# A change to a kernel

A Trainium2 kernel in raw Bass. Each change is traced through the code before it is run; then its result is given, and at the end why.

## The inputs

From the reference program:

~~~python
D_MODEL = 1024
BATCH = 1
SEQ = 512
DEPTH = 1
MEM_LEN = 256
MLA_HEADS = 8
MLA_Q_RANK = 384
MLA_KV_RANK = 128
MLA_NOPE = 64
MLA_ROPE = 32
MLA_V = 64
Q_BLOCK = 128
RET_HEADS = 4
RET_DK = 64
RET_DV = 128
RET_CHUNK = 128
X_HEADS = 4
X_DH = 128
N_BRANCH = 3
PEER_HEADS = 8
PEER_N_KEYS = 128
PEER_N_EXPERTS = PEER_N_KEYS * PEER_N_KEYS
PEER_TOPK = 16
PEER_DQ = 256
PEER_DHALF = PEER_DQ // 2
PEER_TOKEN_BLOCK = 128
ROPE_BASE = 10000.0
EPS = 1e-6
IN_SPLITS = (MLA_Q_RANK, MLA_KV_RANK, MLA_ROPE,
             RET_HEADS * RET_DK, RET_HEADS * RET_DK, RET_HEADS * RET_DV, RET_HEADS * RET_DV,
             X_HEADS * X_DH, N_BRANCH * D_MODEL)
IN_COLS = sum(IN_SPLITS)
kernel_name = "hybrid_mla_retention_memxattn_peer"
~~~

The reference program's inputs, by name, type and shape:

~~~text
x: float32 [1, 512, 1024]
mem: float32 [1, 256, 1024]
positions: int32 [1, 512]
attn_norm_g: float32 [1, 1024]
w_in: float32 [1, 1024, 5664]
mla_q_norm_g: float32 [1, 384]
w_uq: float32 [1, 384, 768]
mla_kv_norm_g: float32 [1, 128]
w_ukv: float32 [1, 128, 1024]
mla_qn_g: float32 [1, 96]
mla_kn_g: float32 [1, 96]
w_o_mla: float32 [1, 512, 1024]
ret_gn_g: float32 [1, 4, 128]
w_o_ret: float32 [1, 512, 1024]
mem_norm_g: float32 [1, 1024]
w_mem_kv: float32 [1, 1024, 1024]
x_qn_g: float32 [1, 128]
x_kn_g: float32 [1, 128]
w_o_cross: float32 [1, 512, 1024]
w_out: float32 [1, 1024, 1024]
ffn_norm_g: float32 [1, 1024]
peer_w_q: float32 [1, 1024, 2048]
peer_keys: float32 [1, 8, 2, 128, 128]
peer_u: float32 [1, 16384, 1024]
peer_v: float32 [1, 16384, 1024]
~~~

## The kernel

This version passes the check below. Parts that the changes do not touch are left out, as marked.

~~~python
from contextlib import ExitStack
import numpy as np
import concourse.bass as bass
from concourse import mybir
F32 = mybir.dt.float32
I32 = mybir.dt.int32
U32 = mybir.dt.uint32
ALU = mybir.AluOpType
ACT = mybir.ActivationFunctionType
AX = mybir.AxisListType
P = 128
D = 1024
S = 512
M = 256
T = S // P
KD = D // P
HA, NOPE, ROPE, VD = 8, 64, 32, 64
QK = NOPE + ROPE
QR, KVR = 384, 128
HR, RK, RV = 4, 64, 128
HX, XD = 4, 128
HP, NK, TOP = 8, 128, 16
EPS = 1e-6
SPLITS = (QR, KVR, ROPE, HR * RK, HR * RK, HR * RV, HR * RV, HX * XD, 3 * D)
OFF = [sum(SPLITS[:i]) for i in range(len(SPLITS))]
(C_Q, C_KV, C_KR, R_Q, R_K, R_V, R_G, X_Q, GATES) = OFF
COLS = sum(SPLITS)
CHUNKS = 12
CW = COLS // CHUNKS
EARLY = 6
LATE = ((CHUNKS - 2, 1), (CHUNKS - 2, 2), (CHUNKS - 2, 3), (CHUNKS - 1, 1), (CHUNKS - 1, 2), (CHUNKS - 1, 3))
UNITS = [(c, t) for c in range(EARLY, CHUNKS) for t in range(T) if (c, t) not in LATE] + list(LATE)
FIRST_LATE = len(UNITS) - len(LATE)
SLOT = KD * 512
NEG = -1e30
ATT_SCALE = QK ** -0.5
MEM_SCALE = XD ** -0.5
RING = 4
GAIN_LOADS, CONSTANT_LOADS = 5, 7
TWO_PI = 6.283185307179586
# ... lines 41 to 43 left out
PI_LOW = 3.1415925
ROUND = 12582912.0
GELU_A, GELU_B = 0.7978845608028654, 0.044715
K_ID = 0
K_DECAY = K_ID + P
K_XI = K_DECAY + HR * P
K_ZETA = K_XI + HR * P
K_IOTA = K_ZETA + HR
K_INV = K_IOTA + TOP
K_END = K_INV + 48
FRONT_USES = ([("cT", 4), ("xqT", 5), ("q0", 2), ("q1", 3), ("kv0", 2), ("kv1", 3),
# ... lines 55 to 62 left out
SETUP_USES = {2: EARLY, 3: EARLY, 4: EARLY, 5: EARLY, 6: 4, 7: 4}
BANK, ORDER, PER_BANK = {}, {}, {b: 0 for b in SETUP_USES}
# ... lines 65 to 67 left out
EVENTS = {"c_stats": 6, "c_rstd": 1, "c_normed": 6, "r_roped": 1, "kz": 1, "rg_tanh": 1,
          "qk_roped": 1, "ro_stats": 4, "ro_done": 1, "p_exp": HA, "gate_tanh": 3, "merged": 1, "mem_max": 2,
          "f_stats": 1, "f_rstd": 1, "xn_scaled": 1, "xn_done": 1, "best_sub": 1, "best_exp": 1, "handed": 1, "handed_rest": 1}
LAST_PRODUCT = ["kv1", "y0b", "y1b", "y2b", "ha", "hb", "pq0", "pq1", "pq2", "pq3"]
CHUNKS_PER_TILE = len(LAST_PRODUCT)
KEPT = HP - 2
DVE_LINKS = 150
PEER_LINKS = HP * 3
STEPS = (["stats", "latent_rstd", "latent_scale", "turn_latents", "turn_ret", "q_proj", "kv_proj", "ret_scores",
# ... lines 77 to 81 left out
         + ["top3", "choice3", "place3"])
STEP = {name: i for i, name in enumerate(STEPS)}
QUANTUM = 2
QUANTA = (HP - 1) * TOP // QUANTUM
WEIGHTS = [1.8 if i >= STEP["query1"] else 1.0 for i in range(len(STEPS))]
PLACE = [sum(WEIGHTS[:i]) / (sum(WEIGHTS) + 1) for i in range(len(STEPS))]
UNITS_AFTER = {"stats": 2, "latent_rstd": 1, "latent_scale": 1, "kv_proj": 1, "ret_scores": 1, "qk_stats": 1,
               "ret_out": 1, "qk_norm": 1, "qk_rope": 1, **{f"att{i}": 1 for i in range(HA - 1)}, "att_out": 1,
               "score3": 2, "top3": 4}
assert sum(UNITS_AFTER.values()) == len(UNITS)
def build(nc, a, out):
    with ExitStack() as ctx:
        def sb(name, shape, dt=F32):
            return ctx.enter_context(nc.sbuf_tensor(name, shape, dt))
        def sem(name):
            return ctx.enter_context(nc.semaphore(name))
        wring = sb("wring", [P, 2, SLOT])
        ub = sb("ub", [P, RING, D])
        vb = sb("vb", [P, RING, D])
        pa = sb("pa", [P, GATES])
# ... lines 102 to 109 left out
        work = sb("work", [P, 4096])
# ... lines 111 to 141 left out
        ps = [ctx.enter_context(nc.psum_tensor(f"bank{b}", [P, 512], F32)) for b in range(8)]
        proj = nc.dram_tensor("proj_scratch", (S, COLS), F32, kind="Internal").ap()
# ... lines 144 to 152 left out
        scores = work[:, 0:2048].rearrange("p (h n) -> p h n", n=NK)
        cand = work[:, 2048:4096].rearrange("p (h n) -> p h n", n=TOP * TOP)
        hot = work[:, 0:2048].rearrange("p (h k j) -> p h k j", k=TOP, j=TOP)
        kTh = kT[:, :].rearrange("p (h s) -> p h s", s=S)
        memT = kT[:, 0:KD * M].rearrange("p (k m) -> p k m", m=M)
        memN = kT[:, KD * M:KD * M + 2 * D].rearrange("p (m d) -> p m d", d=D)
        xT = ub[:, :, :].rearrange("p r d -> p (r d)").rearrange("p (k s) -> p k s", s=S)
        stage = vb[:, :, :].rearrange("p r d -> p (r d)")[:, 0:2 * T * CW].rearrange("p (b t n) -> p b t n", b=2, t=T)
        pqT, cT, res = ssb, oT, merged
        rqT, rkT = mT[0:RK, 0:HR, :], mT[0:RK, HR:2 * HR, :]
        inner = merged[:, 0:HR * P].rearrange("p (h n) -> p h n", n=P)
        rxT = merged[0:RK, HR * P:2 * HR * P].rearrange("p (h n) -> p h n", n=P)
        rstd_x, rstd_m, c_st, qk_st = small[:, 0:4], small[:, 4:6], small[:, 8:14], small[:, 16:32]
        ro_st, f_st, mem_st, l_att = small[:, 32:36], small[:, 36:37], small[:, 40:42], small[:, 48:56]
# ... lines 167 to 174 left out
        w_in = [sem("weights_in_0"), sem("weights_in_1")]
        full = {b: sem(f"psum_full_{b}") for b in SETUP_USES}
        drained = {b: sem(f"psum_drained_{b}") for b in SETUP_USES}
        ev = {n: sem("ev_" + n) for n in EVENTS}
        s_parked = [sem("stage_parked_0"), sem("stage_parked_1")]
        s_pa, s_gt, s_h, s_mask = sem("projection_in"), sem("gates_in"), sem("residual_in"), sem("mask_in")
        s_sums, s_rope = sem("setup_sums"), sem("setup_rope")
        s_rstd, s_angles, s_mem_g, s_mem_keys = sem("setup_rstd"), sem("setup_angles"), sem("setup_mem_gain"), sem("memory_keys")
        s_x_g, s_ready = sem("setup_x_gain"), sem("setup_ready")
        units_done, unit_drained = sem("gate_units_done"), [sem("gate_unit_drained_0"), sem("gate_unit_drained_1")]
        dve_chain, act_chain = sem("dve_chain"), sem("act_chain")
        peer_chain = sem("peer_chain")
        u_in = [sem(f"u_in_{r}") for r in range(RING)]
        v_in = [sem(f"v_in_{r}") for r in range(RING)]
        dots, gelu_in, gelu_tanh = sem("dots_done"), sem("gelu_in"), sem("gelu_tanh")
        s_wts, s_diag, v_used = sem("weights_ready"), sem("diag_ready"), sem("v_used")
        s_taken, s_out = sem("sum_taken"), sem("out_stored")
        FULL = {name: full[b] for name, b in BANK.items()}
        DRAINED = {name: drained[b] for name, b in BANK.items()}
        def bank_free(name, t):
            return DRAINED[name], SETUP_USES[BANK[name]] + t * PER_BANK[BANK[name]] + ORDER[name]
        def computed(name, t):
            return FULL[name], SETUP_USES[BANK[name]] + t * PER_BANK[BANK[name]] + ORDER[name] + 1
        def in_sbuf(name, t):
            return DRAINED[name], SETUP_USES[BANK[name]] + t * PER_BANK[BANK[name]] + ORDER[name] + 1
        def event(name, t, k=None):
            return ev[name], t * EVENTS[name] + (EVENTS[name] if k is None else k)
        def key_tiles(t):
            return 1 if isinstance(t, int) else T
        def units_before(c):
            return sum(1 for chunk, _ in UNITS[:FIRST_LATE] if chunk < c)
        block = ctx.enter_context(nc.Block())
        @block.sync
        def _(sp):
            def w_in_chunk(i, b):
                if isinstance(i, int):
                    sp.wait_ge(full[7], 2 * b + 1)
                else:
                    sp.wait_ge(full[5], 2 * i + b - 1)
                    sp.nop(nofuse=True)
                sp.dma_start(wring[:, b, 0:KD * CW].rearrange("p (k n) -> p k n", n=CW),
                             a["w_in"][2 * i + b] if isinstance(i, int) else
                             a["w_in"][bass.ds(2 * i + b, 1), :, :, :].rearrange("o p k n -> p (o k) n"))\
                    .then_inc(w_in[b], 16)
            def gate_chunk(c, late=False):
                if late:
                    sp.wait_ge(*computed(("pq2", "pq3")[c % 2], 0))
                elif c == EARLY:
                    sp.wait_ge(full[5], EARLY)
                elif c == EARLY + 1:
                    sp.wait_ge(*computed("kv1", 0))
                else:
                    sp.wait_ge(units_done, units_before(c - 1))
                b = c % 2 if late else (c + 1) % 2
                sp.dma_start(wring[:, b, 0:KD * CW].rearrange("p (k n) -> p k n", n=CW), a["w_in"][c])\
                    .then_inc(w_in[b], 16)
            def park(i, b):
                for t in range(T):
                    sp.wait_ge(drained[2 + t], 2 * i + b + 1)
                sp.nop(nofuse=True)
                sp.dma_start(proj[:, bass.ds((2 * i + b) * CW, CW)].rearrange("(t p) n -> p t n", p=P),
                             stage[:, b, :, :]).then_inc(s_parked[b], 16)
            def park_gates(c, late=False):
                n = len(UNITS) if late and c == CHUNKS - 1 else FIRST_LATE + len(LATE) // 2 if late else units_before(c + 1)
                sp.wait_ge(unit_drained[0], (n + 1) // 2)
                sp.wait_ge(unit_drained[1], n // 2)
                t0, t1 = (1, T) if late else (0, 1) if (c, 1) in LATE else (0, T)
                sp.dma_start(proj[t0 * P:t1 * P, c * CW:(c + 1) * CW].rearrange("(t p) n -> p t n", p=P),
                             stage[:, c % 2, t0:t1, :]).then_inc(s_parked[c % 2], 16)
            for k, (name, n) in enumerate((("attn_norm_g", KD), ("mem_norm_g", KD), ("mla_q_norm_g", 3),
                                           ("mla_kv_norm_g", 1), ("x_qn_g", 1))):
                at = (0, KD, 2 * KD, 2 * KD + 3, 2 * KD + 4)[k]
                sp.dma_start(gcols[:, at:at + n], a[name]).then_inc(s_gains, 16)
            sp.dma_start(memT, a["memT"].rearrange("(k p) m -> p k m", p=P)).then_inc(s_memT, 16)
            for b in range(2):
                sp.dma_start(wring[:, b, :].rearrange("p (k n) -> p k n", n=512),
                             a["w_mem_kv"].rearrange("o (k p) n -> p (o k) n", p=P)[:, :, b * 512:b * 512 + 512])\
                    .then_inc(w_in[b], 16)
                if b:
                    continue
# ... lines 255 to 257 left out
                for dst, name in ((grow[:, :], "ffn_norm_g"), (gnrow[:, :], "ret_gn_g"), (qkrow[:, 0, :], "mla_qn_g"),
                                  (qkrow[:, 1, :], "mla_kn_g"), (mkrow[:, :], "x_kn_g")):
                    src = a[name]
                    if name == "ret_gn_g":
                        src = src.rearrange("o h d -> o (h d)")
                    sp.dma_start(dst, src.broadcast_to((P, src.shape[1]))).then_inc(s_const, 16)
            sp.dma_start(hx[:, :, :], a["x"].rearrange("o (t p) d -> p (o t) d", p=P)).then_inc(s_x, 16)
            sp.dma_start(xT, a["xT"].rearrange("(k p) s -> p k s", p=P)).then_inc(s_xT, 16)
            w_in_chunk(0, 0)
            sp.dma_start(keysT[:, :, :], a["keysT"]).then_inc(s_keys, 16)
# ... lines 268 to 272 left out
            def chunk_sources():
                for name in ("w_o_mla", "w_o_ret", "w_o_cross"):
                    yield a[name].rearrange("o (k p) n -> p (o k) n", p=P), 1024, 4
                w_out = a["w_out"].rearrange("o (k p) n -> p (o k) n", p=P)
                for c in range(2):
                    yield w_out[:, :, c * 512:c * 512 + 512], 512, 8
                w_q = a["peer_w_q"].rearrange("o (k p) n -> p (o k) n", p=P)
                for c in range(4):
                    yield w_q[:, :, c * 512:c * 512 + 512], 512, 8
            def weights(t, c):
                b = c % 2
                if c >= 2:
                    sp.wait_ge(*computed(LAST_PRODUCT[c - 2], t))
                else:
                    sp.wait_ge(*computed(LAST_PRODUCT[c - 2], t - 1))
                sp.nop(nofuse=True)
                load_weights(c)
            def load_weights(c):
                b = c % 2
                if c == 0:
                    sp.dma_start(wring[:, b, 0:3 * HA * QK].rearrange("p (k n) -> p k n", n=HA * QK),
                                 a["w_uq"].rearrange("o (k p) n -> p (o k) n", p=P)).then_inc(w_in[b], 16)
                    sp.dma_start(wring[:, b, 2304:2304 + 1024], a["w_ukv"].rearrange("o p n -> (o p) n"))\
                        .then_inc(w_in[b], 16)
                else:
                    src, n, k = list(chunk_sources())[c - 1]
                    sp.dma_start(wring[:, b, :].rearrange("p (k n) -> p k n", n=n), src).then_inc(w_in[b], 16)
            def front(t):
                rows = bass.ds(t * P, P)
                sp.wait_ge(*event("ro_done", t - 1))
                sp.nop(nofuse=True)
                sp.dma_start(pa[:, :], proj[rows, 0:GATES]).then_inc(s_pa, 16)
                sp.wait_ge(*in_sbuf(f"s{HA - 1}", t - 1))
                sp.nop(nofuse=True)
                sp.dma_start(mask[:, :], a["mask"][rows, :]).then_inc(s_mask, 16)
                sp.wait_ge(*event("handed_rest", t - 1))
                sp.nop(nofuse=True)
                sp.dma_start(h_next, a["x"].rearrange("o s d -> (o s) d")[rows, :]).then_inc(s_h, 16)
                weights(t, 0)
                weights(t, 1)
                for br in range(3):
                    sp.wait_ge(*in_sbuf(f"y{(br - 1) % 3}b", t if br else t - 1))
                    sp.nop(nofuse=True)
                    sp.dma_start(gt[:, :], proj[rows, GATES + br * D:GATES + br * D + D]).then_inc(s_gt, 16)
                    weights(t, 2 + br)
                for c in range(5, CHUNKS_PER_TILE):
                    weights(t, c)
            def store(t):
                sp.wait_ge(s_taken, t + 2)
                sp.nop(nofuse=True)
                sp.dma_start(out.rearrange("o s d -> (o s) d")[bass.ds(t * P, P), :], res[:, :]).then_inc(s_out, 16)
                sp.wait_ge(s_out, 16 * (t + 1))
                sp.nop(nofuse=True)
            def first_front():
                sp.wait_ge(full[5], EARLY - 1)
                load_weights(0)
                park(EARLY // 2 - 1, 0)
                gate_chunk(EARLY)
                park(EARLY // 2 - 1, 1)
                sp.dma_start(mask[:, :], a["mask"][0:P, :]).then_inc(s_mask, 16)
                for b in range(2):
                    sp.wait_ge(s_parked[b], 16 * (EARLY // 2))
                sp.dma_start(pa[:, :], proj[0:P, 0:GATES]).then_inc(s_pa, 16)
                sp.wait_ge(s_ready, 1)
                sp.dma_start(h_next, a["x"][0, 0:P, :]).then_inc(s_h, 16)
                for c in range(EARLY + 1, CHUNKS):
                    gate_chunk(c)
                    park_gates(c - 1)
                sp.wait_ge(units_done, units_before(CHUNKS - 1))
                load_weights(1)
                for br in range(3):
                    for b in range(2):
                        sp.wait_ge(s_parked[b], 16 * (EARLY // 2 + br + 1))
                    if br:
                        sp.wait_ge(*in_sbuf(f"y{br - 1}b", 0))
                    sp.dma_start(gt[:, :], proj[0:P, GATES + br * D:GATES + br * D + D]).then_inc(s_gt, 16)
                    if br == 0:
                        park_gates(CHUNKS - 1)
                        sp.wait_ge(units_done, FIRST_LATE)
                        load_weights(2)
                    else:
                        weights(0, 2 + br)
                for c in range(5, CHUNKS_PER_TILE):
                    weights(0, c)
                for c in (CHUNKS - 2, CHUNKS - 1):
                    gate_chunk(c, late=True)
                for c in (CHUNKS - 2, CHUNKS - 1):
                    park_gates(c, late=True)
                for b in range(2):
                    sp.wait_ge(s_parked[b], 16 * (CHUNKS // 2 + 1))
            first_front()
            with sp.Fori(1, T) as t:
                front(t)
                store(t - 1)
            store(T - 1)
        @block.gpsimd
        def _(pool):
            def gather(dst, table, t, h, k, arrived, used):
                n = t * (HP * TOP) + h * TOP + k
                pool.wait_ge(used, n + 1)
                pool.nop(nofuse=True)
                pool.indirect_dma_start(dst[:, k % RING, :], None, table, bass.IndirectOffsetOnAxis(
                    ap=idx[:, h * TOP + k:h * TOP + k + 1], axis=0)).then_inc(arrived[k % RING], 16)
            def head(u=None, v=None):
                for k in range(TOP):
                    if u:
                        gather(ub, a["peer_u"], *u, k, u_in, dots)
                    if v:
                        gather(vb, a["peer_v"], *v, k, v_in, v_used)
            def heads(t):
                for h in range(1, HP):
                    if h == KEPT:
                        pool.wait_ge(*event("handed_rest", t))
                    head((t, h), (t, h - 1))
            pool.wait_ge(*event("handed", 0))
            pool.wait_ge(units_done, len(UNITS))
            head((0, 0))
            for b in range(2):
                pool.wait_ge(s_parked[b], 16 * (CHUNKS // 2 + 1))
            with pool.Fori(1, T) as t:
                heads(t - 1)
                pool.wait_ge(*event("handed", t))
                head((t, 0), (t - 1, HP - 1))
            heads(T - 1)
            head(v=(T - 1, HP - 1))
        @block.scalar
        def _(act):
            A = nc.scalar.activation
            def setup():
                act.wait_ge(s_memN, 16)
                for m in range(2):
                    if m:
                        act.wait_ge(s_sums, m)
                    A(merged[:, :], memN[:, m, :], ACT.Square, scale=D ** -0.5,
                      accum_out=rstd_m[:, m:m + 1]).then_inc(s_sums, 1)
                act.wait_ge(s_x, 16)
                for t in range(T):
                    act.wait_ge(s_sums, 2 + t)
                    A(merged[:, :], hx[:, t, :], ACT.Square, scale=D ** -0.5,
                      accum_out=rstd_x[:, t:t + 1]).then_inc(s_sums, 1)
                act.wait_ge(s_angles, 1)
                for i in range(2):
                    A(rope[:, :, i, :], work[:, 192 * (1 + i):192 * (2 + i)].rearrange("p (t n) -> p t n", n=48),
                      ACT.Sin).then_inc(s_rope, 1)
            def drain_projection(i):
                for b in range(2):
                    for t in (0, 2):
                        act.wait_ge(full[2 + t], 2 * i + b + 1)
                        if not isinstance(i, int):
                            act.wait_ge(s_parked[b], 16 * i)
                        A(stage[:, b, t, :], ps[2 + t][:, 0:CW], ACT.Copy, scale=rstd_x[:, t:t + 1])\
                            .then_inc(drained[2 + t], 1)
            def gate_unit(u):
                c, t = UNITS[u]
                if u % 2 and u < FIRST_LATE:
                    return
                act.wait_ge(units_done, u + 1)
                act.wait_ge(s_parked[c % 2], 16 * (c // 2 if u < FIRST_LATE else CHUNKS // 2))
                A(stage[:, c % 2, t, :], ps[u % 2][:, 0:CW], ACT.Copy, scale=rstd_x[:, t:t + 1])\
                    .then_inc(unit_drained[u % 2], 1)
            setup()
            act.wait_ge(s_rstd, 1)
            drain_projection(0)
            with act.Fori(1, EARLY // 2) as i:
                drain_projection(i)
            def gate_tanh(t, br):
                act.wait_ge(s_gt, 16 * (3 * t + br + 1))
                A(gt[:, :], gt[:, :], ACT.Tanh, scale=0.5).then_inc(ev["gate_tanh"], 1)
            def front(t):
                yield STEP["stats"]
# ... lines 443 to 445 left out
                for j, (at, n) in enumerate(parts):
                    A(tmp[:, junk[j]:junk[j] + n], pa[:, at:at + n], ACT.Square, scale=n ** -0.5,
                      accum_out=c_st[:, j:j + 1]).then_inc(ev["c_stats"], 1)
                A(rth[:, :], pa[:, R_G:R_G + 512], ACT.Tanh, scale=0.5).then_inc(ev["rg_tanh"], 1)
                yield STEP["latent_scale"]
                act.wait_ge(*event("c_rstd", t))
                for j, (at, n) in enumerate(parts):
                    A(pa[:, at:at + n], pa[:, at:at + n], ACT.Copy, scale=c_st[:, j:j + 1]).then_inc(ev["c_normed"], 1)
                yield STEP["turn_latents"]
                act.wait_ge(*computed("cT", t))
# ... lines 456 to 460 left out
                bank = ps[BANK["xqT"]]
                A(xqT[:, :, :], bank[:, :], ACT.Copy, scale=gcols[:, 2 * KD + 4:2 * KD + 5]).then_inc(DRAINED["xqT"], 1)
                yield STEP["ret_out"]
                act.wait_ge(*computed("ro", t))
# ... lines 465 to 498 left out
                act.wait_ge(*computed("roT", t))
                A(oT[:, :, :], ps[BANK["roT"]][:, :], ACT.Copy, scale=0.5).then_inc(DRAINED["roT"], 1)
                gate_tanh(t, 1)
                yield STEP["mem_probs"]
                for h in range(HX):
                    act.wait_ge(*event("mem_max", t, h // 2 + 1))
                    ins = A(ssb[:, h // 2, (h % 2) * M:(h % 2) * M + M], ps[6 + h // 2][:, (h % 2) * M:(h % 2) * M + M],
                            ACT.Exp, scale=MEM_SCALE, bias=mmax[:, h:h + 1], accum_out=l_mem[:, h:h + 1])
# ... lines 507 to 523 left out
                act.wait_ge(*in_sbuf("hb", t))
                A(tmp[:, :], h_next, ACT.Square, scale=D ** -0.5, accum_out=f_st).then_inc(ev["f_stats"], 1)
                yield STEP["xn"]
                act.wait_ge(*event("f_rstd", t))
                A(xn_next, h_next, ACT.Copy, scale=f_st).then_inc(ev["xn_scaled"], 1)
                yield STEP["turn_xn"]
                for i in range(2):
                    act.wait_ge(*computed(f"xT{i}", t))
                    nc.scalar.copy(mT[:, 4 * i:4 * i + 4, :], ps[BANK[f"xT{i}"]][:, :]).then_inc(DRAINED[f"xT{i}"], 1)
                for c in range(4):
                    yield STEP[f"query_end{c}"]
# ... lines 535 to 539 left out
                yield STEP["choice3"]
                act.wait_ge(*event("best_sub", t))
                A(besub, besub, ACT.Exp).then_inc(ev["best_exp"], 1)
            def peer_tanh(t, h):
                act.wait_ge(gelu_in, t * HP + h + 1)
                A(acts[:, 2, :], acts[:, 2, :], ACT.Tanh, scale=GELU_A).then_inc(gelu_tanh, 1)
            def peer(u, v, k0):
                for k in range(k0, k0 + QUANTUM):
                    if v:
                        t, h = v
                        n = t * (HP * TOP) + h * TOP + k
                        if k == 0:
                            act.wait_ge(s_wts, t * HP + h + 1)
                        act.wait_ge(v_used, n + 1)
                        A(diag[:, k % RING, :], ident, ACT.Copy, scale=wts[:, h % 2, k:k + 1]).then_inc(s_diag, 1)
                if u and k0 + QUANTUM == TOP:
                    peer_tanh(*u)
            weave(front, peer, gate_unit, act)
        @block.tensor
        def _(pe):
            mm, tr = nc.tensor.matmul, nc.tensor.transpose
            def project(i, b):
                pe.wait_ge(w_in[b], 16 * (i + 2))
                w = wring[:, b, 0:KD * CW].rearrange("p (k n) -> p k n", n=CW)
                for t in range(T):
                    if b or not isinstance(i, int):
                        pe.wait_ge(drained[2 + t], 2 * i + b)
                    for k in range(KD):
                        ins = mm(ps[2 + t][:, 0:CW], xT[:, k, t * P:(t + 1) * P], w[:, k, :],
                                 start=(k == 0), stop=(k == KD - 1))
                    ins.then_inc(full[2 + t], 1)
            def gate_unit(u):
                c, t = UNITS[u]
                if u < FIRST_LATE:
                    b, loads = (c + 1) % 2, c // 2 + (4 if c % 2 else 2)
                else:
                    b, loads = c % 2, 1 + CHUNKS // 2 + 5 + (2 if c % 2 == 0 else 1)
                pe.wait_ge(w_in[b], 16 * loads)
                if u >= 2:
                    pe.wait_ge(unit_drained[u % 2], u // 2)
                w = wring[:, b, 0:KD * CW].rearrange("p (k n) -> p k n", n=CW)
                for k in range(KD):
                    ins = mm(ps[u % 2][:, 0:CW], xT[:, k, t * P:(t + 1) * P], w[:, k, :],
                             start=(k == 0), stop=(k == KD - 1))
                ins.then_inc(units_done, 1)
                if u == len(UNITS) - 1:
                    pe.wait_ge(unit_drained[0], len(UNITS) // 2)
                    pe.wait_ge(unit_drained[1], len(UNITS) // 2)
            def memory_product(j):
                c, m = divmod(j, 2)
                pe.wait_ge(w_in[c], 16)
                if j >= 2:
                    pe.wait_ge(drained[6 + j % 2], 2)
                w = wring[:, c, :].rearrange("p (k n) -> p k n", n=512)
                for k in range(KD):
                    ins = mm(ps[6 + j % 2][:, :], memT[:, k, m * P:(m + 1) * P], w[:, k, :],
                             start=(k == 0), stop=(k == KD - 1))
                ins.then_inc(full[6 + j % 2], 1)
            def memory_turn(j):
                pe.wait_ge(s_mem_keys, j + 1)
                for h in range(2):
                    ins = tr(ps[6 + j % 2][:, h * P:(h + 1) * P], tmp[:, 256 * j + h * XD:256 * j + (h + 1) * XD], ident)
                ins.then_inc(full[6 + j % 2], 1)
# ... lines 603 to 618 left out
                project(i, 1)
            def weights(t, c):
                b = c % 2
                if c == 0 and isinstance(t, int):
                    pe.wait_ge(w_in[b], 16 * (1 + EARLY // 2 + 2))
                else:
                    setup_loads = 1 + CHUNKS // 2 + (0 if isinstance(t, int) else 1)
                    pe.wait_ge(w_in[b], 16 * (setup_loads + (2 if b == 0 else 1) + t * (6 if b == 0 else 5) + c // 2))
                return wring[:, b, :]
            def turn(bank, src, n, rows=P):
                for j in range(n):
                    ins = tr(bank[0:rows, j * P:(j + 1) * P], src(j), ident)
                return ins
            def branch_out(t, c, names, src):
                pe.wait_ge(*in_sbuf(src, t))
                w = weights(t, c).rearrange("p (k n) -> p k n", n=1024)
                for i, name in enumerate(names):
                    pe.wait_ge(*bank_free(name, t))
                    bank = ps[BANK[name]]
                    for k in range(4):
                        ins = mm(bank[:, :], oT[:, k, :], w[:, k, i * 512:i * 512 + 512], start=(k == 0), stop=(k == 3))
                    ins.then_inc(FULL[name], 1)
            def front(t):
                yield STEP["turn_latents"]
                pe.wait_ge(*event("c_normed", t))
                pe.wait_ge(*bank_free("cT", t))
                turn(ps[BANK["cT"]], lambda j: pa[:, C_Q + j * P:C_Q + (j + 1) * P], 4).then_inc(FULL["cT"], 1)
                pe.wait_ge(*bank_free("xqT", t))
                turn(ps[BANK["xqT"]], lambda j: pa[:, X_Q + j * P:X_Q + (j + 1) * P], 4).then_inc(FULL["xqT"], 1)
                yield STEP["turn_ret"]
                pe.wait_ge(*event("r_roped", t))
                for name, at in (("rqT", R_Q), ("rkT", R_K)):
                    pe.wait_ge(*bank_free(name, t))
                    pe.nop(nofuse=True)
                    turn(ps[BANK[name]], lambda j: pa[:, at + j * RK:at + (j + 1) * RK], 4, RK).then_inc(FULL[name], 1)
                yield STEP["q_proj"]
                pe.wait_ge(*in_sbuf("cT", t))
# ... lines 656 to 682 left out
                ins.then_inc(FULL["ro"], 1)
                pe.wait_ge(*event("kz", t))
                pe.wait_ge(*bank_free("rinc", t))
                for h in range(HR):
# ... lines 687 to 689 left out
                for step, names in (("turn_q", ("qT0", "qT1")), ("turn_k", ("kT0", "kT1"))):
                    yield STEP[step]
                    pe.wait_ge(*event("qk_roped", t))
                    for name in names:
                        at = ("qT0", "qT1", "kT0", "kT1").index(name)
                        pe.wait_ge(*bank_free(name, t))
                        turn(ps[BANK[name]], lambda j: qk[:, 4 * at + j, :], 4, QK).then_inc(FULL[name], 1)
                for step in range(HA + 3):
                    yield STEP[f"att{step}"]
# ... lines 699 to 805 left out
            def peer(u, v, k0):
                if not v:
                    return
                t, h = v
                if h == 0 and k0 == 0:
                    pe.wait_ge(s_taken, t + 1)
                for k in range(k0, k0 + QUANTUM):
                    n = t * (HP * TOP) + h * TOP + k
                    pe.wait_ge(s_diag, n + 1)
                    pe.wait_ge(v_in[k % RING], 16 * (t * (HP * TOP // RING) + h * (TOP // RING) + k // RING + 1))
                    for i in range(2):
                        ins = mm(ps[i][:, :], diag[:, k % RING, :], vb[:, k % RING, i * 512:i * 512 + 512],
                                 start=(h == 0 and k == 0), stop=(h == HP - 1 and k == TOP - 1))
                    ins.then_inc(v_used, 1)
            weave(front, peer, gate_unit, pe)
        @block.vector
        def _(dve):
            V = nc.vector
            def make_link(chain, base):
                state_ = {"n": 0}
                def link(ins, hold=False):
                    state_["n"] += 1
                    ins.then_inc(chain, 1)
                    dve.wait_ge(chain, base + state_["n"])
                    if hold:
                        dve.nop(nofuse=True)
                return link, state_
            def rsqrt(link, x, n):
                y, s = nwt[:, 0:n], nwt[:, 16:16 + n]
                link(V.tensor_scalar(x, x, EPS, None, ALU.add))
                link(V.tensor_scalar(y.bitcast(U32), x.bitcast(U32), 1, None, ALU.logical_shift_right))
                link(V.tensor_scalar(y.bitcast(I32), y.bitcast(I32), -1.0, 1597463007.0, ALU.mult, ALU.add))
                for _ in range(3):
                    link(V.scalar_tensor_tensor(out=s, in0=y, scalar=-0.5, in1=y, op0=ALU.mult, op1=ALU.mult))
                    link(V.tensor_tensor(s, s, x, ALU.mult))
                    link(V.scalar_tensor_tensor(out=y, in0=s, scalar=1.5, in1=y, op0=ALU.add, op1=ALU.mult))
                return y
# ... lines 843 to 857 left out
            def memory_keys(j):
# ... lines 859 to 865 left out
                sqk = kz[:, :, :].rearrange("p h n -> p (h n)").rearrange("p (h n) -> p h n", n=XD)
                V.tensor_scalar(keys, kv[:, :, 0:XD], rstd_m[:, m:m + 1], None, ALU.mult).then_inc(drained[bank], 1)
                dve.wait_ge(drained[bank], use + 1)
                link(V.tensor_tensor(sqk, keys, keys, ALU.mult))
# ... lines 870 to 875 left out
            def memory_keys_out(j):
                c, m = divmod(j, 2)
                bank, use = 6 + j % 2, 2 * (j // 2)
                dve.wait_ge(full[bank], use + 2)
                V.tensor_copy(mkT[:, 2 * c:2 * c + 2, m * P:(m + 1) * P],
                              ps[bank][:, 0:256].rearrange("p (h n) -> p h n", n=P)).then_inc(drained[bank], 1)
# ... lines 882 to 899 left out
            def drain_projection(i, b):
                for t in (1, 3):
                    if not isinstance(i, int):
                        dve.wait_ge(s_parked[b], 16 * i)
                    dve.wait_ge(full[2 + t], 2 * i + b + 1)
                    V.tensor_scalar(stage[:, b, t, :], ps[2 + t][:, 0:CW], rstd_x[:, t:t + 1], None, ALU.mult)\
                        .then_inc(drained[2 + t], 1)
            def gate_unit(u):
                c, t = UNITS[u]
                if u % 2 == 0 or u >= FIRST_LATE:
                    return
                dve.wait_ge(units_done, u + 1)
                dve.wait_ge(s_parked[c % 2], 16 * (c // 2))
                V.tensor_scalar(stage[:, c % 2, t, :], ps[1][:, 0:CW], rstd_x[:, t:t + 1], None, ALU.mult)\
                    .then_inc(unit_drained[1], 1)
            dve.wait_ge(s_gains, 16 * GAIN_LOADS)
            dve.wait_ge(s_memT, 16)
            for k in range(KD):
                ins = V.tensor_scalar(memT[:, k, :], memT[:, k, :], gcols[:, KD + k:KD + k + 1], None, ALU.mult)
            ins.then_inc(s_mem_g, 1)
# ... lines 920 to 936 left out
            y = rsqrt(link, rstd_x, T)
            V.tensor_copy(rstd_x, y).then_inc(s_rstd, 1)
            dve.wait_ge(s_rstd, 1)
            angles()
# ... lines 941 to 943 left out
            with dve.Fori(1, EARLY // 2) as i:
                drain_projection(i, 0)
                drain_projection(i, 1)
            dve.wait_ge(s_rope, 2)
            V.memset(kT[:, :], 0.0).then_inc(s_ready, 1)
            setup_links = _n["n"]
# ... lines 950 to 1012 left out
            def spread(x, heads, n):
                return x.rearrange("p (h o) -> p h o", o=1).broadcast_to((P, heads, n))
            def front(t):
# ... lines 1016 to 1083 left out
                V.tensor_tensor(flat, flat, rth[:, :], ALU.mult).then_inc(ev["ro_done"], 1)
# ... lines 1085 to 1136 left out
                for c in range(4):
# ... lines 1138 to 1143 left out
                    place(link, t, c)
                dve.wait_ge(*event("best_exp", t))
                link(V.tensor_reduce(gsum, besub, AX.X, ALU.add))
                link(V.reciprocal(gsum, gsum))
# ... lines 1148 to 1151 left out
            def handoff(t):
                V.tensor_copy(idx[:, 0:KEPT * TOP], idxn[:, 0:KEPT * TOP])
                V.tensor_copy(gate[:, :], gaten[:, :])
                V.tensor_copy(xn_cur, xn_next).then_inc(ev["handed"], 1)
                dve.wait_ge(*event("handed", t))
            def handoff_rest(t):
                V.tensor_copy(idx[:, KEPT * TOP:], idxn[:, KEPT * TOP:])
                V.tensor_copy(h_cur, h_next).then_inc(ev["handed_rest"], 1)
                dve.wait_ge(*event("handed_rest", t))
            def peer(u, v, k0):
                if not u:
                    return
                t, h = u
                for k in range(k0, k0 + QUANTUM):
                    dve.wait_ge(u_in[k % RING], 16 * (t * (HP * TOP // RING) + h * (TOP // RING) + k // RING + 1))
                    V.tensor_tensor_reduce(out=ub[:, k % RING, :], in0=ub[:, k % RING, :], in1=xn_cur, scale=1.0,
                                           scalar=0.0, op0=ALU.mult, op1=ALU.add, accum_out=acts[:, 0, k:k + 1])\
                        .then_inc(dots, 1)
                if k0 + QUANTUM < TOP:
                    return
                link, n = make_link(peer_chain, t * PEER_LINKS + h * 3)
                dve.wait_ge(dots, RING + t * (HP * TOP) + (h + 1) * TOP)
                x, c = acts[:, 0, :], acts[:, 1, :]
                link(V.tensor_tensor(c, x, x, ALU.mult))
                link(V.tensor_scalar(c, c, GELU_B, 1.0, ALU.mult, ALU.add))
                V.tensor_tensor(acts[:, 2, :], c, x, ALU.mult).then_inc(gelu_in, 1)
                link(V.tensor_tensor(acts[:, 3, :], x, gate[:, h * TOP:(h + 1) * TOP], ALU.mult))
                dve.wait_ge(gelu_tanh, t * HP + h + 1)
                V.scalar_tensor_tensor(out=wts[:, h % 2, :], in0=acts[:, 2, :], scalar=1.0, in1=acts[:, 3, :],
                                       op0=ALU.add, op1=ALU.mult).then_inc(s_wts, 1)
            def finish(t):
                dve.wait_ge(v_used, RING + (t + 1) * HP * TOP)
                if isinstance(t, int):
                    dve.wait_ge(s_out, 16 * t)
                for i in range(2):
                    ins = V.tensor_tensor(res[:, i * 512:i * 512 + 512], ps[i][:, :], h_cur[:, i * 512:i * 512 + 512], ALU.add)
                ins.then_inc(s_taken, 1)
                dve.wait_ge(s_taken, t + 2)
            weave(front, peer, gate_unit, dve, handoff, handoff_rest, finish)
_LG = np.log(1.0 - 2.0 ** (-5.0 - np.arange(HR, dtype=np.float32))).astype(np.float32)
CHUNK_DECAY = [float(x) for x in np.exp(_LG * np.float32(P))]
def weave(front, peer, gate_unit, eng, handoff=None, handoff_rest=None, finish=None):
    steps, unit = front(0), 0
# ... lines 1195 to 1198 left out
        for _ in range(UNITS_AFTER.get(name, 0)):
            gate_unit(unit)
            unit += 1
    if handoff:
        handoff(0)
        handoff_rest(0)
    for k in range(0, TOP, QUANTUM):
        peer((0, 0), None, k)
    with eng.Fori(1, T) as t:
        steps = front(t)
        reached = next(steps)
        for q in range(QUANTA):
            h, k = divmod(q * QUANTUM, TOP)
# ... lines 1212 to 1228 left out
_DIRECT = ["x", "mem", "ffn_norm_g", "ret_gn_g", "mla_qn_g", "mla_kn_g", "x_kn_g", "w_uq", "w_ukv", "w_o_mla", "w_o_ret", "w_o_cross", "w_out",
           "w_mem_kv", "peer_w_q"]
def kernel(**inputs):
# ... lines 1232 to 1253 left out
    for at, d in ((K_INV, ROPE), (K_INV + ROPE // 2, RK)):
# ... lines 1255 to 1259 left out
    for name, arr in laid.items():
        arr = np.ascontiguousarray(arr)
        arrays["in_" + name] = arr
        aps[name] = nc.dram_tensor("in_" + name, arr.shape, mybir.dt.from_np(arr.dtype), kind="ExternalInput").ap()
    out = nc.dram_tensor("out_0", (1, S, D), F32, kind="ExternalOutput").ap()
# ... lines 1265 to 1268 left out
~~~

## The check

Each version is built for the chip and then run in the instruction-level simulator with its race detector on. The run must end, and the outputs must be finite and agree with the reference within bounds. A version can fail by a data race, a semaphore race, a deadlock, NaN or inf, wrong values, a read of memory that it has not written, or a refusal by the build. The simulator fills memory that was never written with NaN and refuses most reads of bytes that still belong to an earlier tile.

## Change 1, to the kernel above

~~~diff
--- before.py
+++ after.py
@@ -28,9 +28,10 @@
 CHUNKS = 12
 CW = COLS // CHUNKS
 EARLY = 6
-LATE = ((CHUNKS - 2, 1), (CHUNKS - 2, 2), (CHUNKS - 2, 3), (CHUNKS - 1, 1), (CHUNKS - 1, 2), (CHUNKS - 1, 3))
-UNITS = [(c, t) for c in range(EARLY, CHUNKS) for t in range(T) if (c, t) not in LATE] + list(LATE)
-FIRST_LATE = len(UNITS) - len(LATE)
+NEEDED = [(c, t) for c in range(EARLY, CHUNKS) for t in range(T if c < EARLY + 2 else 1)]
+LATE = [(c, t) for c in (CHUNKS - 2, CHUNKS - 1) for t in range(1, T)]
+FINAL = [(c, t) for c in (CHUNKS - 4, CHUNKS - 3) for t in range(1, T)]
+UNITS = NEEDED + LATE + FINAL
 SLOT = KD * 512
 NEG = -1e30
 ATT_SCALE = QK ** -0.5
@@ -85,10 +86,9 @@
 QUANTA = (HP - 1) * TOP // QUANTUM
 WEIGHTS = [1.8 if i >= STEP["query1"] else 1.0 for i in range(len(STEPS))]
 PLACE = [sum(WEIGHTS[:i]) / (sum(WEIGHTS) + 1) for i in range(len(STEPS))]
-UNITS_AFTER = {"stats": 2, "latent_rstd": 1, "latent_scale": 1, "kv_proj": 1, "ret_scores": 1, "qk_stats": 1,
-               "ret_out": 1, "qk_norm": 1, "qk_rope": 1, **{f"att{i}": 1 for i in range(HA - 1)}, "att_out": 1,
-               "score3": 2, "top3": 4}
-assert sum(UNITS_AFTER.values()) == len(UNITS)
+UNITS_AFTER = {"stats": 2, "latent_rstd": 1, "latent_scale": 1, "kv_proj": 1, "qk_stats": 1, "ret_out": 1, "qk_norm": 1,
+               "qk_rope": 1, "att0": 1, "att2": 1, "att4": 1, "score3": 2, "top3": 4}
+assert sum(UNITS_AFTER.values()) == len(NEEDED + LATE)
 def build(nc, a, out):
     with ExitStack() as ctx:
         def sb(name, shape, dt=F32):
@@ -156,8 +156,8 @@
         kTh = kT[:, :].rearrange("p (h s) -> p h s", s=S)
         memT = kT[:, 0:KD * M].rearrange("p (k m) -> p k m", m=M)
         memN = kT[:, KD * M:KD * M + 2 * D].rearrange("p (m d) -> p m d", d=D)
-        xT = ub[:, :, :].rearrange("p r d -> p (r d)").rearrange("p (k s) -> p k s", s=S)
-        stage = vb[:, :, :].rearrange("p r d -> p (r d)")[:, 0:2 * T * CW].rearrange("p (b t n) -> p b t n", b=2, t=T)
+        xT = vb[:, :, :].rearrange("p r d -> p (r d)").rearrange("p (k s) -> p k s", s=S)
+        stage = ub[:, :, :].rearrange("p r d -> p (r d)")[:, 0:2 * T * CW].rearrange("p (b t n) -> p b t n", b=2, t=T)
         pqT, cT, res = ssb, oT, merged
         rqT, rkT = mT[0:RK, 0:HR, :], mT[0:RK, HR:2 * HR, :]
         inner = merged[:, 0:HR * P].rearrange("p (h n) -> p h n", n=P)
@@ -181,6 +181,8 @@
         s_sums, s_rope = sem("setup_sums"), sem("setup_rope")
         s_rstd, s_angles, s_mem_g, s_mem_keys = sem("setup_rstd"), sem("setup_angles"), sem("setup_mem_gain"), sem("memory_keys")
         s_x_g, s_ready = sem("setup_x_gain"), sem("setup_ready")
+        s_stage_left, s_rest_parked = sem("stage_left"), sem("rest_parked")
+        s_extra = sem("first_gate_chunk_in")
         units_done, unit_drained = sem("gate_units_done"), [sem("gate_unit_drained_0"), sem("gate_unit_drained_1")]
         dve_chain, act_chain = sem("dve_chain"), sem("act_chain")
         peer_chain = sem("peer_chain")
@@ -201,8 +203,15 @@
             return ev[name], t * EVENTS[name] + (EVENTS[name] if k is None else k)
         def key_tiles(t):
             return 1 if isinstance(t, int) else T
-        def units_before(c):
-            return sum(1 for chunk, _ in UNITS[:FIRST_LATE] if chunk < c)
+        def unit_of(c, t):
+            return UNITS.index((c, t))
+        def unit_stage(u):
+            c, t = UNITS[u]
+            if (c, t) in FINAL:
+                return work[:, (u - unit_of(*FINAL[0])) * CW:(u - unit_of(*FINAL[0]) + 1) * CW]
+            if t and c == CHUNKS - 1:
+                return pa[:, (t - 1) * CW:t * CW]
+            return stage[:, c % 2, t, :]
         block = ctx.enter_context(nc.Block())
         @block.sync
         def _(sp):
@@ -216,16 +225,22 @@
                              a["w_in"][2 * i + b] if isinstance(i, int) else
                              a["w_in"][bass.ds(2 * i + b, 1), :, :, :].rearrange("o p k n -> p (o k) n"))\
                     .then_inc(w_in[b], 16)
-            def gate_chunk(c, late=False):
-                if late:
-                    sp.wait_ge(*computed(("pq2", "pq3")[c % 2], 0))
+            def gate_chunk(c, t):
+                b = c % 2
+                if (c, t) in FINAL:
+                    sp.wait_ge(units_done, unit_of(c + 2, t) + T - 1)
+                elif t:
+                    sp.wait_ge(*computed(("pq2", "pq3")[b], 0))
                 elif c == EARLY:
+                    sp.wait_ge(s_rope, 2)
+                    sp.dma_start(work[:, 0:KD * CW].rearrange("p (k n) -> p k n", n=CW), a["w_in"][c]).then_inc(s_extra, 16)
+                    return
+                elif c == EARLY + 1:
                     sp.wait_ge(full[5], EARLY)
-                elif c == EARLY + 1:
+                elif c == EARLY + 2:
                     sp.wait_ge(*computed("kv1", 0))
                 else:
-                    sp.wait_ge(units_done, units_before(c - 1))
-                b = c % 2 if late else (c + 1) % 2
+                    sp.wait_ge(units_done, unit_of(c - 1, 0))
                 sp.dma_start(wring[:, b, 0:KD * CW].rearrange("p (k n) -> p k n", n=CW), a["w_in"][c])\
                     .then_inc(w_in[b], 16)
             def park(i, b):
@@ -234,13 +249,24 @@
                 sp.nop(nofuse=True)
                 sp.dma_start(proj[:, bass.ds((2 * i + b) * CW, CW)].rearrange("(t p) n -> p t n", p=P),
                              stage[:, b, :, :]).then_inc(s_parked[b], 16)
-            def park_gates(c, late=False):
-                n = len(UNITS) if late and c == CHUNKS - 1 else FIRST_LATE + len(LATE) // 2 if late else units_before(c + 1)
+            def park_gates(c, t0):
+                u = unit_of(c, t0)
+                t1 = 1 if t0 == 0 and c >= EARLY + 2 else T
+                n = u + t1 - t0
                 sp.wait_ge(unit_drained[0], (n + 1) // 2)
                 sp.wait_ge(unit_drained[1], n // 2)
-                t0, t1 = (1, T) if late else (0, 1) if (c, 1) in LATE else (0, T)
-                sp.dma_start(proj[t0 * P:t1 * P, c * CW:(c + 1) * CW].rearrange("(t p) n -> p t n", p=P),
-                             stage[:, c % 2, t0:t1, :]).then_inc(s_parked[c % 2], 16)
+                parked = s_parked[c % 2]
+                if t0:
+                    parked = s_stage_left if c == CHUNKS - 2 else s_rest_parked
+                if (c, t0) in FINAL:
+                    at = (u - unit_of(*FINAL[0])) * CW
+                    src = work[:, at:at + (t1 - t0) * CW].rearrange("p (t n) -> p t n", n=CW)
+                elif t0 and c == CHUNKS - 1:
+                    src = pa[:, 0:(t1 - t0) * CW].rearrange("p (t n) -> p t n", n=CW)
+                else:
+                    src = stage[:, c % 2, t0:t1, :]
+                sp.dma_start(proj[t0 * P:t1 * P, c * CW:(c + 1) * CW].rearrange("(t p) n -> p t n", p=P), src)\
+                    .then_inc(parked, 16)
             for k, (name, n) in enumerate((("attn_norm_g", KD), ("mem_norm_g", KD), ("mla_q_norm_g", 3),
                                            ("mla_kv_norm_g", 1), ("x_qn_g", 1))):
                 at = (0, KD, 2 * KD, 2 * KD + 3, 2 * KD + 4)[k]
@@ -326,8 +352,9 @@
             def first_front():
                 sp.wait_ge(full[5], EARLY - 1)
                 load_weights(0)
+                gate_chunk(EARLY, 0)
                 park(EARLY // 2 - 1, 0)
-                gate_chunk(EARLY)
+                gate_chunk(EARLY + 1, 0)
                 park(EARLY // 2 - 1, 1)
                 sp.dma_start(mask[:, :], a["mask"][0:P, :]).then_inc(s_mask, 16)
                 for b in range(2):
@@ -335,10 +362,11 @@
                 sp.dma_start(pa[:, :], proj[0:P, 0:GATES]).then_inc(s_pa, 16)
                 sp.wait_ge(s_ready, 1)
                 sp.dma_start(h_next, a["x"][0, 0:P, :]).then_inc(s_h, 16)
-                for c in range(EARLY + 1, CHUNKS):
-                    gate_chunk(c)
-                    park_gates(c - 1)
-                sp.wait_ge(units_done, units_before(CHUNKS - 1))
+                for c in range(EARLY + 2, CHUNKS):
+                    park_gates(c - 2, 0)
+                    gate_chunk(c, 0)
+                park_gates(CHUNKS - 2, 0)
+                sp.wait_ge(units_done, len(NEEDED))
                 load_weights(1)
                 for br in range(3):
                     for b in range(2):
@@ -347,19 +375,22 @@
                         sp.wait_ge(*in_sbuf(f"y{br - 1}b", 0))
                     sp.dma_start(gt[:, :], proj[0:P, GATES + br * D:GATES + br * D + D]).then_inc(s_gt, 16)
                     if br == 0:
-                        park_gates(CHUNKS - 1)
-                        sp.wait_ge(units_done, FIRST_LATE)
+                        park_gates(CHUNKS - 1, 0)
+                        sp.wait_ge(units_done, unit_of(CHUNKS - 1, 0))
                         load_weights(2)
                     else:
                         weights(0, 2 + br)
                 for c in range(5, CHUNKS_PER_TILE):
                     weights(0, c)
                 for c in (CHUNKS - 2, CHUNKS - 1):
-                    gate_chunk(c, late=True)
+                    gate_chunk(c, 1)
                 for c in (CHUNKS - 2, CHUNKS - 1):
-                    park_gates(c, late=True)
-                for b in range(2):
-                    sp.wait_ge(s_parked[b], 16 * (CHUNKS // 2 + 1))
+                    gate_chunk(c - 2, 1)
+                    park_gates(c, 1)
+                for c in (CHUNKS - 4, CHUNKS - 3):
+                    park_gates(c, 1)
+                sp.wait_ge(s_stage_left, 16)
+                sp.wait_ge(s_rest_parked, 16 * 3)
             first_front()
             with sp.Fori(1, T) as t:
                 front(t)
@@ -385,10 +416,11 @@
                         pool.wait_ge(*event("handed_rest", t))
                     head((t, h), (t, h - 1))
             pool.wait_ge(*event("handed", 0))
+            for b in range(2):
+                pool.wait_ge(s_parked[b], 16 * (CHUNKS // 2))
+            pool.wait_ge(s_stage_left, 16)
+            head((0, 0))
             pool.wait_ge(units_done, len(UNITS))
-            head((0, 0))
-            for b in range(2):
-                pool.wait_ge(s_parked[b], 16 * (CHUNKS // 2 + 1))
             with pool.Fori(1, T) as t:
                 heads(t - 1)
                 pool.wait_ge(*event("handed", t))
@@ -424,11 +456,16 @@
                             .then_inc(drained[2 + t], 1)
             def gate_unit(u):
                 c, t = UNITS[u]
-                if u % 2 and u < FIRST_LATE:
+                if u % 2 and u < len(NEEDED):
                     return
                 act.wait_ge(units_done, u + 1)
-                act.wait_ge(s_parked[c % 2], 16 * (c // 2 if u < FIRST_LATE else CHUNKS // 2))
-                A(stage[:, c % 2, t, :], ps[u % 2][:, 0:CW], ACT.Copy, scale=rstd_x[:, t:t + 1])\
+                if (c, t) in FINAL:
+                    act.wait_ge(*event("handed", 0))
+                elif c == CHUNKS - 1 and t:
+                    act.wait_ge(*event("ro_done", 0))
+                else:
+                    act.wait_ge(s_parked[c % 2], 16 * (c // 2 if u < len(NEEDED) else CHUNKS // 2))
+                A(unit_stage(u), ps[u % 2][:, 0:CW], ACT.Copy, scale=rstd_x[:, t:t + 1])\
                     .then_inc(unit_drained[u % 2], 1)
             setup()
             act.wait_ge(s_rstd, 1)
@@ -568,16 +605,23 @@
                         ins = mm(ps[2 + t][:, 0:CW], xT[:, k, t * P:(t + 1) * P], w[:, k, :],
                                  start=(k == 0), stop=(k == KD - 1))
                     ins.then_inc(full[2 + t], 1)
+            def slot_loads(b):
+                return 1 + EARLY // 2 + (2 if b == 0 else 3)
             def gate_unit(u):
                 c, t = UNITS[u]
-                if u < FIRST_LATE:
-                    b, loads = (c + 1) % 2, c // 2 + (4 if c % 2 else 2)
+                b = c % 2
+                if c == EARLY:
+                    pe.wait_ge(s_extra, 16)
+                    w = work[:, 0:KD * CW].rearrange("p (k n) -> p k n", n=CW)
                 else:
-                    b, loads = c % 2, 1 + CHUNKS // 2 + 5 + (2 if c % 2 == 0 else 1)
-                pe.wait_ge(w_in[b], 16 * loads)
+                    w = wring[:, b, 0:KD * CW].rearrange("p (k n) -> p k n", n=CW)
+                    if u < len(NEEDED):
+                        loads = 1 + EARLY // 2 + (2 if b == 0 else 0) + (c - EARLY - (0 if b == 0 else 1)) // 2 + b
+                    else:
+                        loads = slot_loads(b) + 5 + (2 if b == 0 else 1) + (0 if (c, t) in LATE else 1)
+                    pe.wait_ge(w_in[b], 16 * loads)
                 if u >= 2:
                     pe.wait_ge(unit_drained[u % 2], u // 2)
-                w = wring[:, b, 0:KD * CW].rearrange("p (k n) -> p k n", n=CW)
                 for k in range(KD):
                     ins = mm(ps[u % 2][:, 0:CW], xT[:, k, t * P:(t + 1) * P], w[:, k, :],
                              start=(k == 0), stop=(k == KD - 1))
@@ -622,8 +666,8 @@
                 if c == 0 and isinstance(t, int):
                     pe.wait_ge(w_in[b], 16 * (1 + EARLY // 2 + 2))
                 else:
-                    setup_loads = 1 + CHUNKS // 2 + (0 if isinstance(t, int) else 1)
-                    pe.wait_ge(w_in[b], 16 * (setup_loads + (2 if b == 0 else 1) + t * (6 if b == 0 else 5) + c // 2))
+                    late = 0 if isinstance(t, int) else 2
+                    pe.wait_ge(w_in[b], 16 * (slot_loads(b) + late + (2 if b == 0 else 1) + t * (6 if b == 0 else 5) + c // 2))
                 return wring[:, b, :]
             def turn(bank, src, n, rows=P):
                 for j in range(n):
@@ -906,11 +950,11 @@
                         .then_inc(drained[2 + t], 1)
             def gate_unit(u):
                 c, t = UNITS[u]
-                if u % 2 == 0 or u >= FIRST_LATE:
+                if u % 2 == 0 or u >= len(NEEDED):
                     return
                 dve.wait_ge(units_done, u + 1)
                 dve.wait_ge(s_parked[c % 2], 16 * (c // 2))
-                V.tensor_scalar(stage[:, c % 2, t, :], ps[1][:, 0:CW], rstd_x[:, t:t + 1], None, ALU.mult)\
+                V.tensor_scalar(unit_stage(u), ps[1][:, 0:CW], rstd_x[:, t:t + 1], None, ALU.mult)\
                     .then_inc(unit_drained[1], 1)
             dve.wait_ge(s_gains, 16 * GAIN_LOADS)
             dve.wait_ge(s_memT, 16)
@@ -1202,6 +1246,8 @@
     if handoff:
         handoff(0)
         handoff_rest(0)
+    for unit in range(len(NEEDED + LATE), len(UNITS)):
+        gate_unit(unit)
     for k in range(0, TOP, QUANTUM):
         peer((0, 0), None, k)
     with eng.Fori(1, T) as t:
~~~

### Trace

1. The diff in order.
   - `NEEDED`, `LATE` and `FINAL` replace the unit order. `UNITS_AFTER` now covers only needed and late units.
   - `xT` moves to `vb` and `stage` to `ub`.
   - `s_stage_left`, `s_rest_parked` and `s_extra` are added. `unit_stage` sends drains to `stage`, `pa` or `work`.
   - `gate_chunk` has new waits and slot parity `c % 2`. Chunk 6 goes to `work`.
   - `park_gates` has new sources and semaphores, and `first_front` a new order.
   - The gpsimd waits before `head((0, 0))` change.
   - ACT, PE and DVE `gate_unit` and the PE `weights` counts change.
   - `weave` runs the final units after the handoff.

2. Shapes. COLS is 5664, so CW is 472. One chunk is 8*472 = 3776 columns, within `work`'s 4096. `FINAL` takes 6*472 = 2832 columns of `work`. Three tiles of chunk 11 take 1416 of `pa`'s 2592. `stage` takes 2*4*472 = 3776 of 4096, and `xT` exactly 4096. No access leaves its tensor, and no allocation grows.

3. Unit numbers. Chunk 6 is units 0-3, chunk 7 is 4-7, and (8..11, 0) are 8-11. Chunk 10 late is 12-14, chunk 11 late 15-17, chunk 8 final 18-20, chunk 9 final 21-23. `UNITS_AFTER` sums to 2+1+1+1+1+1+1+1+1+1+1+2+4 = 18, so the assert holds. The added loop issues 18 to 23.

4. Load counts, slot 0. The memory load and three early chunks give 4, and `load_weights(0)` gives 6. Chunk 8 gives 7, and the formula is 4+2+1+0 = 7. Chunk 10 gives 8, formula 4+2+2. `load_weights(2)` gives 9, and `weights(0,2)` is 6+0+2+1 = 9. Weight chunk 8 gives 12. Late chunk 10 is 13 (6+5+2) and final chunk 8 is 14. At t=1, c=0, the formula is 6+2+2+6 = 16, and 14 plus two loads is 16.

5. Slot 1. It is 4 after setup; chunk 7 makes 5, chunk 9 makes 6, chunk 11 makes 7, and `load_weights(1)` makes 8. The formulas give 5, 6, 7, and 7+1+0 = 8. Weight chunk 9 makes 12, late chunk 11 makes 13 (7+5+1), final chunk 9 makes 14. At t=1, c=1, 7+2+1+5 = 15 matches. These counts close.

6. Are slots overwritten under a reader? Chunk 7 waits `full[5] >= 6`, so early chunk 5 is finished. Chunk 8 waits for `kv1`, the last product on `load_weights(0)`. Chunk 9 waits for 8 units, chunk 10 for 9, chunk 11 for 10. `load_weights(1)` waits for 12 and `load_weights(2)` for 11. Late loads wait for pq2 and pq3. Final chunk 8 waits for 12+3 = 15, final chunk 9 for 15+3 = 18. TensorE matmuls complete in program order, as the Trainium skill's TensorE page states, so each count covers the slot's earlier units.

7. Can `front(1)` replace slots still used by final units? Its early waits on pq2 and pq3 at tile 0 are already met. But `first_front` ends with `sp.wait_ge(s_rest_parked, 16 * 3)`. Its third contribution is `park_gates(9, 1)`, which needs drained counts 12 and 12, so all 24 units have run.

8. Stage reuse. Early parks bring each `s_parked` to 48. Chunks 6, 8, 10 bring bank 0 to 64, 80, 96; bank 1 likewise. Unit 8 waits 64, unit 10 waits 80. Late units 12-14 wait 96, so chunk 6's tile slots are free. A later park cannot supply an earlier wait's count: park(8) needs unit 8's drain, which waited for park(6); park(10) needs unit 10's, which waited for park(8).

9. Drain counts. park(6) needs 2 and 2, park(7) 4 and 4, park(8) 5 and 4, park(9) 5 and 5, park(10) 6 and 5, park(11) 6 and 6. Late and final parks need (8,7), (9,9), (11,10), (12,12). PE waits `u // 2` for its bank. ACT handles even units and everything from 12; DVE handles odd units below 12.

10. Is there a cycle? Units 0-3 need `s_extra`; its load waits only for `full[5]` at 5 and `s_rope`. Unit 4 needs chunk 7, loaded before the parks of chunk 6. park(6) comes before chunk 8's `kv1` wait and depends only on units 0-3. Unit 8 stands at `qk_rope`, and chunk 9 needs only units 0-7. `gate_chunk(8, 1)` needs unit 14, `gate_chunk(9, 1)` unit 17; both precede the handoff. Final ACT drains wait on `handed`, incremented by DVE before its peer work, and SP's queue needs nothing from gpsimd. No cycle appears in the printed lines.

11. Gate reads. `br=0` reads columns 2592-3616, chunks 5-7, at parked 64. `br=1` reads 3616-4640, chunks 7-9, at 80. `br=2` reads 4640-5664, chunks 9-11, at 96. Rows of tiles 1-3 are protected by the closing `s_stage_left` and `s_rest_parked` waits.

12. Gathers. `head((0, 0))` writes `ub`, now the stage. All stage readers are covered by `s_parked >= 96` and `s_stage_left >= 16`; chunk 11 late and the final units use other buffers. `vb` holds `xT` for PE until unit 23. The first `v` gather is in `heads`, after `pool.wait_ge(units_done, len(UNITS))`.

13. `pa` as staging. ACT waits for `ro_done`, but `rinc` may read R_V (1056-1568), which overlaps 0-1416. Does `ro_done` cover that? ACT also waits `units_done >= 16`, and PE issues unit 15 much later than `ret_out`, so the read is complete. The next `pa` load follows `s_rest_parked`.

14. `work` first receives chunk 6. The last printed setup reads are the two Sin calls, covered by `sp.wait_ge(s_rope, 2)`. Units 0-3 read it. DVE's unit 3 waits `units_done >= 4`, so DVE writes after `latent_scale` are ordered. Whether DVE uses `work` as scratch earlier in `front` sits in omitted lines; the printed views are the product-key stage's scores.

15. `work` then receives the final units. ACT waits `handed`; the printed copies after it touch `idxn` and `h_next`, whose declarations are omitted. At t=1 `front` cannot produce new scores before its `pa` and weights arrive, and SP issues those after `s_rest_parked` reaches 48, so the store's source is safe. Using one semaphore for three stores is safe because only the full 48 is awaited.

16. Operands. ACT and DVE read banks 0 and 1 and write fp32 SBUF; PE reads fp32 weights from `work`; DMA touches only SBUF and DRAM. PE's last unit still waits 12 and 12 before peer products reuse banks 0 and 1.

17. No fault follows from the printed lines. The riskiest access is chunk 6 in `work`, closed by `s_rope` before the write and by `units_done` after; the remaining doubt is omitted scratch use. The forecast is a pass.

Verdict before the run: it passes the check (chance of passing: 77 in 100).

### Result

The version passed the check.

## Why change 1 passed

A near version failed with a semaphore race:

~~~text
SemaphoreRace: SP (I-233) increments semaphore 142:stage_parked_0 from 112 to 128 and is not ordered after Pool (I-382)'s wait for it >= 112, which can be met by SP (I-225) (incremented it to 112) and also by this update: on hardware the wait may pass after either.
~~~

From that version to this one:

~~~diff
--- before.py
+++ after.py
@@ -182,4 +182,5 @@
         s_rstd, s_angles, s_mem_g, s_mem_keys = sem("setup_rstd"), sem("setup_angles"), sem("setup_mem_gain"), sem("memory_keys")
         s_x_g, s_ready = sem("setup_x_gain"), sem("setup_ready")
+        s_stage_left, s_rest_parked = sem("stage_left"), sem("rest_parked")
         s_extra = sem("first_gate_chunk_in")
         units_done, unit_drained = sem("gate_units_done"), [sem("gate_unit_drained_0"), sem("gate_unit_drained_1")]
@@ -255,4 +256,7 @@
                 sp.wait_ge(unit_drained[0], (n + 1) // 2)
                 sp.wait_ge(unit_drained[1], n // 2)
+                parked = s_parked[c % 2]
+                if t0:
+                    parked = s_stage_left if c == CHUNKS - 2 else s_rest_parked
                 if (c, t0) in FINAL:
                     at = (u - unit_of(*FINAL[0])) * CW
@@ -263,5 +267,5 @@
                     src = stage[:, c % 2, t0:t1, :]
                 sp.dma_start(proj[t0 * P:t1 * P, c * CW:(c + 1) * CW].rearrange("(t p) n -> p t n", p=P), src)\
-                    .then_inc(s_parked[c % 2], 16)
+                    .then_inc(parked, 16)
             for k, (name, n) in enumerate((("attn_norm_g", KD), ("mem_norm_g", KD), ("mla_q_norm_g", 3),
                                            ("mla_kv_norm_g", 1), ("x_qn_g", 1))):
@@ -386,6 +390,6 @@
                 for c in (CHUNKS - 4, CHUNKS - 3):
                     park_gates(c, 1)
-                for b in range(2):
-                    sp.wait_ge(s_parked[b], 16 * (CHUNKS // 2 + 2))
+                sp.wait_ge(s_stage_left, 16)
+                sp.wait_ge(s_rest_parked, 16 * 3)
             first_front()
             with sp.Fori(1, T) as t:
@@ -413,6 +417,7 @@
                     head((t, h), (t, h - 1))
             pool.wait_ge(*event("handed", 0))
-            pool.wait_ge(s_parked[0], 16 * (CHUNKS // 2 + 1))
-            pool.wait_ge(s_parked[1], 16 * (CHUNKS // 2))
+            for b in range(2):
+                pool.wait_ge(s_parked[b], 16 * (CHUNKS // 2))
+            pool.wait_ge(s_stage_left, 16)
             head((0, 0))
             pool.wait_ge(units_done, len(UNITS))
~~~

It could most easily have broken at Pool's waits before `head((0, 0))`, which overwrites `ub`, now the buffer behind `stage`. After the six setup and needed parks of each parity, `s_parked[b]` stands at 96. Row tiles 1-3 of chunk 10 then go out under `s_stage_left`, and the other three late stores under `s_rest_parked`, through `parked = s_stage_left if c == CHUNKS - 2 else s_rest_parked`. So Pool waits for 96, the last value of each `s_parked`, and for 16, the only increment of `s_stage_left`. No later increment can meet either wait.

The near version sent all these stores to `s_parked[c % 2]`. On `stage_parked_0`, SP (I-225), by the count the chunk-10 late park, raised it to 112, and SP (I-233), the chunk-8 final park, to 128. Pool (I-382) waited for 112, and nothing ordered the second store after that wait or after the increments it counted. The message states the rule: the wait may pass after either update. The Trainium skill's DMA page gives the chip side: two DMAs in flight on one semaphore can fill the count before the first has landed. `gate_chunk(8, 1)` waits on units and the final drains wait on `handed`; neither is Pool's wait or a wait for the chunk-10 store to land. Reaching 48 on `s_rest_parked` is safe because SP waits only for the total of three.

The trace in hindsight. The forecast was right. Steps 8, 11 and 12 decided it, but for `ub` step 12 checked only that the stage readers are covered. It did not say that 96 and 16 are final values, the point the near version broke, and step 17 named chunk 6 in `work` as the riskiest access instead.

Step 10 is false in "SP's queue needs nothing from gpsimd": `store` waits `s_taken`, whose DVE increment follows `v_used`, which needs Pool's gathers. The waits printed in `first_front` are free of Pool, which is enough to rule out a cycle through Pool at startup. The unit, load and drain counts recount correctly.

Steps 13, 14 and 15 rested partly on left-out lines: the `rinc` operands, DVE scratch in `front`, and the declarations of `idxn` and `h_next`. The pass settles those doubts for the checker.

To carry over. When a change adds DMA stores to a semaphore that another engine waits on at an intermediate value, check that every later increment is ordered after that wait or after the increments it counts; otherwise the wait should sit at that semaphore's final value.
